# A change to a kernel

A Trainium2 kernel in raw Bass. Each change is traced through the code before it is run; then its result is given, and at the end why.

## The inputs

From the reference program:

~~~python
D_MODEL = 1024
BATCH = 1
SEQ = 256
DEPTH = 2
HEAD_DIM = 64
D_MIX = D_MODEL
HA = (D_MIX // 2) // (2 * HEAD_DIM)
HB = (D_MIX // 4) // HEAD_DIM
HC = (D_MIX // 4) // HEAD_DIM
WA = HA * 2 * HEAD_DIM
WB = HB * HEAD_DIM
WC = HC * HEAD_DIM
ROT_DIM = HEAD_DIM // 4
ROPE_THETA = 500000.0
Q_BLOCK = 128
LN_EPS = 1e-5
SUBLN_EPS = 1e-5
DEEPNORM_ALPHA = (2 * DEPTH) ** 0.25
DEEPNORM_BETA = (8 * DEPTH) ** -0.25
SPLIT_SIZES = (WA, WA, WA, WA, WB, WB, WB, HB, WB, WC, WC, WC, WC)
VALUE_SEGMENTS = (2, 6, 11)
D_IN = sum(SPLIT_SIZES)
SPLIT_POINTS = tuple(int(v) for v in np.cumsum(SPLIT_SIZES)[:-1])
DEPTH_2 = 1
ATTN_HEADS = 8
ATTN_HEAD_DIM = 64
ATTN_WIDTH = ATTN_HEADS * ATTN_HEAD_DIM
KV_RANK = 256
IDX_HEADS = 8
IDX_DIM = 64
TOPK_MAX = 256
ATTN_QBLOCK = 64
N_BUCKETS = 32
MAX_DISTANCE = 128
SSM_HEADS = 16
SSM_HEAD_DIM = 64
SSM_INNER = SSM_HEADS * SSM_HEAD_DIM
SSM_GROUPS = 2
SSM_STATE = 128
CONV_WIDTH = 4
CONV_CH = SSM_INNER + 2 * SSM_GROUPS * SSM_STATE
def setup_inputs(seed=0):
    out = dict(first_inputs(seed))
    for name, value in second_inputs(seed + 1).items():
        if name != "x":
            out[name + "_2"] = value
    return out
def setup_inputs(seed=0):
    import zlib
    import numpy as np
    out = dict(_drawn_inputs(seed))
    spreads = {}
    factors = {'b_forget': 34.08,
     'lambda_q1': 3.931,
     'lambda_q2': 2.789,
     'lambda_k2': 3.61,
     'subln_g': 8.0,
     'rel_bias_2': 2.773,
     'norm_mix_2': 3.179,
     'kv_norm_2': 8.0,
     'q_norm_2': 8.0,
     'k_norm_2': 8.0,
     'idx_k_ln_w_2': 6.594,
     'idx_k_ln_b_2': 8.0,
     'conv_b_2': 8.0,
     'd_skip_2': 176.645,
     'ssm_norm_2': 5.919,
     'b_router_2': 20.597,
     'b_gu_2': 31.398,
     'b_dn_2': 37.069,
     'norm_ffn_2': 3.932}
    for name, (base, spread) in spreads.items():
        noise = np.random.default_rng([zlib.crc32(name.encode()), seed]).standard_normal(out[name].shape)
        drawn = base * np.exp(spread * noise) if base else spread * noise
        out[name] = __import__('jax').numpy.asarray(drawn.astype(out[name].dtype))
    for name, factor in factors.items():
        out[name] = (out[name] * factor).astype(out[name].dtype)
    return out
~~~

## The kernel

This version passes the check below. Parts that the changes do not touch are left out, as marked.

~~~python
import math
from contextlib import ExitStack
import numpy as np
import concourse.bass as bass
from concourse import mybir
F32 = mybir.dt.float32
I32 = mybir.dt.int32
ALU = mybir.AluOpType
ACT = mybir.ActivationFunctionType
AX_X = mybir.AxisListType.X
P = 128
BIG = 1e30
RING = 4
BANKS = 7
CAP = 64
LN_EPS = 1e-5
RMS_EPS = 1e-6
HEAD = 64
def layer_lambda(layer):
    return 0.8 - 0.6 * math.exp(-0.3 * layer)
def constants(T):
    i = np.arange(P)
# ... lines 23 to 51 left out
    iota = np.tile(np.arange(CAP, dtype=f), (P, 1))
    return {
# ... lines 54 to 56 left out
        "strict_add": strict_add, "hot": hot, "iota": iota, "fold": np.tile(np.eye(HEAD, dtype=f), (2, 1)),
        "fold_ne": np.tile(np.eye(32, dtype=f), (4, 1)), "mod_sum": mod_sum, "before": up - np.eye(P, dtype=f),
    }
def mixer_moe_kernel(nc, a, out):
    T, D = a["x"].shape[1:]
    NB = T // P
    KC = D // P
    DEPTH = a["w_in"].shape[0]
    NE = a["w_gu_2"].shape[1]
    DE = a["w_dn_2"].shape[2]
    assert (T, D, NB, KC, DE) == (256, 1024, 2, 8, 1024)
    HA, HB, HC = 4, 4, 4
    AH, SH = 8, 16
    TOPK, TOPE = 64, 4
    alpha = (2 * DEPTH) ** 0.25
    W3 = 3 * P
    COLS = 528
    MAX_EXTRA = (TOPE * T - 1) // (CAP + 1)
    TOGETHER = 3
    assert MAX_EXTRA % TOGETHER == 0
    ctx = ExitStack()
    def sem(name):
        return ctx.enter_context(nc.semaphore(name))
    def sb(name, shape, dt=F32, where=ctx):
        return where.enter_context(nc.sbuf_tensor(name, shape, dt))
    consts = constants(T)
    FIRST_CONSTS = ("hot", "cos", "sin", "strict_neg", "strict_add")
# ... lines 84 to 88 left out
    def place_pack(pack, where):
        names, dram = packs[pack]
        tile = sb("k_first" if pack else "k_all", list(dram.shape), where=where)
        at = 0
        for n in names:
            w = consts[n].shape[1]
            K[n] = tile[:, at:at + w]
            at += w
        return tile
# ... lines 98 to 104 left out
    def add_rows(tile, name, source, n):
        rows_of[name] = (tile, vec_tiles[tile])
        row_loads.append((tile, vec_tiles[tile], n, source))
        vec_tiles[tile] += n
# ... lines 109 to 127 left out
    def vec(name, c=0, n=1):
        tile, at = rows_of[name]
        return vecs[:, tile, at + c:at + c + n]
# ... lines 131 to 153 left out
    ring = sb("ring", [P, RING, KC * COLS])
    psum = ctx.enter_context(nc.psum_tensor("psum", [P, BANKS + 1, 512], F32))
# ... lines 156 to 250 left out
    bias_dram = nc.dram_tensor("bias_scratch", (AH, P, 2 * T), F32)
    bias_rows = nc.dram_tensor("bias_rows", (AH, 2 * T), F32)
    forget_dram = nc.dram_tensor("forget_scratch", (HB, T), F32)
    decay_dram = nc.dram_tensor("decay_scratch", (SH, T), F32)
    slot_full = [sem(f"slot_full{i}") for i in range(RING)]
    bank_full = [sem(f"bank_full{i}") for i in range(BANKS)]
    bank_free = [sem(f"bank_free{i}") for i in range(BANKS)]
    events = {}
    def ev(name):
        if name not in events:
            events[name] = sem("e_" + name)
        return events[name]
    groups = []
    occupants, slot_of, use_of, taken_from = [], {}, {}, {}
    def group(name, w, a0, a1, after=None):
        if len(occupants) < RING:
            slot_of[name], use_of[name] = len(occupants), 0
        else:
            old = occupants[0] if after is None else after
            occupants.remove(old)
            slot_of[name], use_of[name], taken_from[name] = slot_of[old], use_of[old] + 1, old
        occupants.append(name)
        groups.append((name, w.rearrange("(k p) n -> p k n", p=P)[:, :, a0:a1]))
    FIRST_GROUPS = [("q", 0, 512), ("k", 512, 1024), ("cqk", 3076, 3588), ("bqk", 2048, 2560),
                    ("bvfg", 2560, 3076), ("va", 1024, 1536), ("cvg", 3588, 4100), ("ga", 1536, 2048)]
    DVE_ADA = (6, 7, 8, 9, 10, 11, 2)
    PE_ADA = (0, 1, 3, 4, 5)
    def ada_group(g, after=None):
        group(f"ada{g}", a["w_ada_2"][0], 512 * g, 512 * g + 512, after)
    def layer_group(l, n, after=None):
        name, a0, a1 = FIRST_GROUPS[n]
        group(f"{name}{l}", a["w_in"][l], a0, a1, after)
    def out_group(l, j, after=None):
        group(f"out{l}.{j}", a["w_out"][l], 512 * j, 512 * j + 512, after)
    for n in range(8):
        layer_group(0, n)
    for j in range(2):
        out_group(0, j)
        ada_group(DVE_ADA[j])
    layer_group(1, 0, after="ada6")
    ada_group(8, after="out0.0")
    ada_group(0, after="ada7")
    ada_group(1, after="out0.1")
    layer_group(1, 1, after="ada8")
    layer_group(1, 2, after="ada0")
    layer_group(1, 3, after="ada1")
    ada_group(9, after="q1")
    layer_group(1, 4, after="k1")
    ada_group(10, after="ada9")
    layer_group(1, 5, after="cqk1")
    layer_group(1, 6, after="ada10")
    ada_group(11, after="bqk1")
    ada_group(2, after="ada11")
    layer_group(1, 7, after="bvfg1")
    out_group(1, 0, after="va1")
    out_group(1, 1, after="cvg1")
    ada_group(3, after="ada2")
    ada_group(4, after="ga1")
    ada_group(5, after="out1.0")
    for name, a0, a1 in [("x0", 2376, 2888), ("x1", 2888, 3400), ("x2", 3400, 3912), ("dtg", 3912, 4440),
                         ("q2", 0, 512), ("kvqi", 512, 1024), ("qkwi", 1024, 1352),
                         ("z0", 1352, 1864), ("z1", 1864, 2376),
                         ("g1", 4440, 4952), ("g2", 4952, 5464), ("g3", 5464, 5976)]:
        if name == "g1":
            group("kvup", a["w_kv_up_2"][0], 0, 1024)
        group(name, a["w_in_2"][0], a0, a1)
    for j in range(2):
        group(f"so{j}", a["w_ssm_o_2"][0], 512 * j, 512 * j + 512)
    group("ao", a["w_attn_o_2"][0], 0, 1024)
    for j in range(2):
        group(f"wo{j}", a["w_out_2"][0], 512 * j, 512 * j + 512)
    place = {name: g for g, (name, _) in enumerate(groups)}
    NG = len(groups)
    def slot_view(slot, k, n):
        return ring[:, slot, 0:k * n].rearrange("p (k n) -> p k n", k=k)
    expert_slot = [slot_of[name] for name in occupants]
    slot_uses = {slot_of[name]: use_of[name] + 1 for name in occupants}
    w_gu = a["w_gu_2"][0].rearrange("e (p k) n -> e p k n", p=P)
    w_dn = a["w_dn_2"][0].rearrange("e (j p i) n -> e p j i n", j=2, p=P)
    PAIRS = NE // 2
    SIXES = (NE - 2) // 6
    SLOTS = 9
    KEPT = SLOTS
    def weight_slot(s):
        if s < RING:
            return ring[:, expert_slot[s], 0:4 * D], slot_full[expert_slot[s]], slot_uses[expert_slot[s]]
        if s == KEPT:
            return w_down_3[:, 3, :], ev("apart_in0"), 1
        tile = w_down_3[:, s - RING, :] if s < SLOTS - 2 else spare[:, :] if s == SLOTS - 2 else nine[:, :]
        return tile, ev(f"tile_full{s}"), 0
    def last_of_all(i, m):
        return isinstance(i, int) and 6 * i + m == NE - 1
    def expert_slot_of(i, m, j):
        if m is None:
            return j, len(range(j, 6 * NE - 1, SLOTS)) + i
        t = 6 * m + j
        if last_of_all(i, m):
            if j == 0:
                return KEPT, 0
            t -= 1
        return t % SLOTS, 4 * i + t // SLOTS
    banks = {}
    slot_last = {}
    def product(eng, name):
        b, n = banks[name]
        eng.wait_ge(bank_full[b], n + 1)
        return psum[:, b, :]
    def read_out(eng, name):
        b, n = banks[name]
        eng.wait_ge(bank_free[b], n + 1)
    def loop_bank(k):
        if k == 3:
            return BANKS
        return banks[("sum0", "sum1", "sum2", "", "ht00", "ht10", "ht11", "ht01")[k]][0]
    values_done = {}
    def flat(v):
        v = v[:, :, :] if len(v.shape) == 3 else v
        return v.rearrange("p a b -> p (a b)")
    def dt2(v):
        return v[:, :, :].rearrange("p b h -> p (b h)")
    def shaped(v, like):
        if len(like.shape) == 3:
            return v.rearrange("p (c t) -> p c t", c=like.shape[1])
        return v
    def row_exp(act, scores, h0, n, maxima, sums, c0, c1, s):
        for h in range(n):
            act.activation(scores[:, h, 0:P], scores[:, h, 0:P], ACT.Exp, bias=maxima[:, c0 + h:c0 + h + 1],
                           accum_out=sums[:, c0 + h:c0 + h + 1])
            ins = act.activation(scores[:, h, P:W3], scores[:, h, P:W3], ACT.Exp,
                                 bias=maxima[:, c1 + h:c1 + h + 1], accum_out=sums[:, c1 + h:c1 + h + 1])
        ins.then_inc(s, 1)
    N_BCAST = 13
    class Chain:
        def __init__(self, eng, name):
            self.eng, self.sem, self.count = eng, sem(name), {}
        def after(self, ins, s=None):
            s = self.sem if s is None else s
            ins.then_inc(s, 1)
            key = str(s)
            self.count[key] = self.count.get(key, 0) + 1
            self.eng.wait_ge(s, self.count[key])
        def free(self, ins, name):
            b, n = banks[name]
            ins.then_inc(bank_free[b], 1)
            self.eng.wait_ge(bank_free[b], n + 1)
    block = ctx.enter_context(nc.Block())
    @block.tensor
    def _(pe):
        def take(name):
            n = len(banks)
            banks[name] = (n % BANKS, n // BANKS)
            if n >= BANKS:
                pe.wait_ge(bank_free[n % BANKS], n // BANKS)
            return psum[:, n % BANKS, :]
        def full(mm, name):
            b, n = banks[name]
            mm.then_inc(bank_full[b], 1)
        def weights(name):
            pe.wait_ge(slot_full[slot_of[name]], 16 * (use_of[name] + 1))
            _, src = groups[place[name]]
            return slot_view(slot_of[name], src.shape[1], src.shape[2])
        def last_of(group_name, product):
            b, n = banks[product]
            slot_last[group_name] = (bank_full[b], n + 1)
        def features(name, w, src, c0, n, m=P, ready=None, y_ready=None, parts=None):
            bank = take(name)
            k_n = w.shape[1]
            ks = range(k_n) if y_ready is None else (4, 5, 6, 7, 0, 1, 2, 3)
            for c in range(n):
                for i, k in enumerate(ks):
                    if ready == 0 and c == 0 and i % 2 == 0:
                        read_out(pe, f"x{i}")
                    elif ready and c == 0 and i == 0:
                        pe.wait_ge(ev("h_first"), ready)
                    elif ready and c == 0 and (i == 1 or i % 2 == 0):
                        pe.wait_ge(ev("h_ready"), 4 * ready + i // 2 - 3)
                    if parts and c == 0 and i % 2 == 0:
                        pe.wait_ge(*parts[i // 2])
                    if y_ready is not None and c == 0 and i % 2 == 0:
                        pe.wait_ge(ev("y_ready"), 4 * y_ready + i // 2 + 1)
                    mm = pe.matmul(bank[0:m, c * T:(c + 1) * T], w[:, k, c0 + c * P:c0 + c * P + m],
                                   src[:, k, :], start=(i == 0), stop=(i == k_n - 1))
            full(mm, name)
        def tokens(name, w, src, blk, c0, n):
            bank = take(name)
            k_n = w.shape[1]
            for k in range(k_n):
                mm = pe.matmul(bank[:, 0:n], src[:, k, blk * P:(blk + 1) * P], w[:, k, c0:c0 + n],
                               start=(k == 0), stop=(k == k_n - 1))
            full(mm, name)
        def sum_chunks(name, src, ks, lhs):
            bank = take(name)
            for n, cs in enumerate(ks):
                for c in cs:
                    mm = pe.matmul(bank[:, n * T:(n + 1) * T], lhs, src[:, c, :],
                                   start=(c == cs[0]), stop=(c == cs[-1]))
            full(mm, name)
        def head_rows(name, q, qc, k, kc, half):
            bank = take(name)
            r = slice(half * HEAD, half * HEAD + HEAD)
            pe.matmul(bank[:, 0:P], q[r, qc, 0:P], k[r, kc, 0:P], start=True, stop=True)
            mm = pe.matmul(bank[:, P:W3], q[r, qc, P:T], k[r, kc, 0:T], start=True, stop=True)
            full(mm, name)
        def turn_rows(name, src):
            bank = take(name)
            for j in range(3):
                mm = pe.transpose(bank[:, j * P:(j + 1) * P], src[:, j * P:(j + 1) * P], ident[:, :])
            full(mm, name)
        def apply_values(bank, c, v, cols, wT, half=None):
            rows = slice(0, P) if half is None else slice(half * HEAD, half * HEAD + HEAD)
            pe.matmul(bank[rows, c * T:(c + 1) * T], v[:, 0, cols], wT[:, 0:T], start=True, stop=False)
            return pe.matmul(bank[rows, c * T + P:(c + 1) * T], v[:, 1, cols], wT[:, T:W3],
                             start=False, stop=True)
# ... lines 464 to 478 left out
        def square_sums_of(tag, cs):
            if cs[0] == 0:
                take(tag + "var")
            bank = psum[:, banks[tag + "var"][0], :]
            for c in cs:
                if c % 2 == 0:
                    pe.wait_ge(ev("sq_d"), 4 * norm_sums.n + c // 2 + 1)
                mm = pe.matmul(bank[:, 0:T], ones_d, wide[:, c, :], start=(c == 0), stop=(c == KC - 1))
            if cs[-1] == KC - 1:
                full(mm, tag + "var")
                norm_sums.n += 1
# ... lines 490 to 533 left out
        for b in range(NB):
            for c in range(KC):
# ... lines 536 to 538 left out
                mm = pe.transpose(x_banks[c // 2][:, at:at + P], x_in[:, b, c * P:(c + 1) * P], ident[:, :])
                if b == NB - 1 and c % 2:
                    full(mm, f"x{c - 1}")
        def late_constants():
# ... lines 543 to 554 left out
        def ada(n):
            for at in range(ada.at, ada.at + n):
# ... lines 557 to 560 left out
                for i in range(2):
                    for q in range(4):
                        k = 2 * q + i
                        mm = pe.matmul(psum[32 * q:32 * q + 32, BANKS, :], condT[:, k, 32 - g:64 - g], w[:, k, :],
                                       start=(g == 0 and i == 0), stop=(g == 5 and i == 1), skip_group_check=True)
                mm.then_inc(ev("ada"), 1)
                slot_last[f"ada{g}"] = (ev("ada"), at + 1)
            ada.at += n
        ada.at = 0
        def ada_parts():
            for n in (range(0, 3), range(3, 7))[ada_parts.l]:
                g, at = DVE_ADA[n], n - 3 * ada_parts.l
                if n == 0:
                    pe.wait_ge(ev("pick_row"), 1)
                pe.wait_ge(ev("mod_part"), n + 1)
                mm = pe.matmul(psum[32 * at:32 * at + 32, BANKS, :], pick_row[:, 32 - g:64 - g],
                               mod_part[:, at, :], start=False, stop=False, skip_group_check=True)
            mm.then_inc(ev("parts_used"), 1)
            ada_parts.l += 1
# ... lines 580 to 582 left out
        def turn_head(l, tag, h):
            pe.wait_ge(ev("w" + tag), 4 * l + h + 1)
            turn_rows(f"{l}.{tag}t{h}", sc[:, 2 * h, :] if tag == "a" else sf[:, h, :])
# ... lines 586 to 605 left out
        for l in range(DEPTH):
            L = f"{l}."
# ... lines 608 to 721 left out
        def narrow(name, w, c0):
            bank = take(name + "4")
            for k in range(KC):
                q = slice(32 * (k % 4), 32 * (k % 4) + 32)
                mm = pe.matmul(bank[q, 0:T], w[:, k, c0:c0 + 32], hT[:, k, :], start=(k < 4), stop=(k >= 4),
                               skip_group_check=True)
            full(mm, name + "4")
        def fold(name, c0, n):
            read_out(pe, name + "4")
            bank = take(name)
            for b in range(NB):
                mm = pe.matmul(bank[:, b * n:(b + 1) * n], quarters[:, b * P:(b + 1) * P],
                               K["fold_ne"][:, c0:c0 + n], start=True, stop=True)
            full(mm, name)
# ... lines 736 to 770 left out
        def square_sums(j, tag, ks):
            bank = take(f"{tag}{j}")
            mm = pe.matmul(bank[:, :], K["half"][:, :], wide[:, ks, :], start=True, stop=True)
            full(mm, f"{tag}{j}")
        def project_aside(p):
            if p < 2:
                w = weights("q2")
                features(f"q2.{p}", w, hT, 256 * p, 2)
                if p:
                    last_of("q2", "q2.1")
            elif p < 4:
                w = weights("kvqi")
                features(("kvl", "qi0")[p - 2], w, hT, 256 * (p - 2), 2)
                if p == 3:
                    last_of("kvqi", "qi0")
                    pe.wait_ge(ev("sq_q"), 1)
                    for j in range(2):
                        square_sums(j, "q2ms", slice(2 * j, 2 * j + 2))
            elif p == 4:
                features("qi1", weights("qkwi"), hT, 0, 2)
                pe.wait_ge(ev("sq_kv"), 1)
                sum_chunks("kvms", wide, [range(4, 6)], means[:, 2, :])
            elif p == 5:
                w = weights("qkwi")
                bank = take("ki")
# ... lines 796 to 827 left out
        def index_rows(h):
            name, r = f"is{h}", slice(h % 2 * HEAD, h % 2 * HEAD + HEAD)
            bank = take(name)
            pe.matmul(bank[:, 0:P], qi[r, h // 2, 0:P], ki[r, 0:P], start=True, stop=True)
            mm = pe.matmul(bank[:, P:W3], qi[r, h // 2, P:T], ki[r, 0:T], start=True, stop=True)
            full(mm, name)
# ... lines 834 to 868 left out
        def turn_2(h):
            pe.wait_ge(ev("w2"), h + 1)
            turn_rows(f"2.t{h}", sc2[:, h, :])
# ... lines 872 to 911 left out
        for j in range(2):
            w = weights(f"wo{j}")
            for i in range(2):
                features(f"wo{2 * j + i}", w, zg, 256 * i, 2, parts=None if (j, i) != (0, 0) else mixed)
                if j and not i:
                    square_sums_of("f.", range(0, 4))
            last_of(f"wo{j}", f"wo{2 * j + 1}")
        square_sums_of("f.", range(4, KC))
        def residual(k):
            b, j = k // 2, k % 2
            for i in range(4):
                mm = pe.matmul(psum[:, loop_bank(k), i * P:(i + 1) * P], xT[:, 4 * j + i, b * P:(b + 1) * P],
                               ident[:, :], start=(i == 0), stop=False, skip_group_check=True)
            mm.then_inc(ev("residual"), 1)
# ... lines 926 to 931 left out
        def router(c):
            q = slice(32 * (c % 4), 32 * (c % 4) + 32)
            return pe.matmul(psum[q, BANKS, 0:T], w_router[:, c, :], hT[:, c, :], start=(c < 4), stop=(c >= 4),
                             skip_group_check=True)
        def turn_tokens(c):
            for b in range(NB):
                name = f"ht{b}{c // 4}"
                mm = pe.transpose(psum[:, banks[name][0], c % 4 * P:c % 4 * P + P], hT[:, c, b * P:(b + 1) * P],
                                  ident[:, :])
                if c % 4 == 3:
                    full(mm, name)
# ... lines 943 to 959 left out
        def old_bank(b):
            pe.wait_ge(bank_free[b], len([1 for x, _ in banks.values() if x == b]))
        def bias(side):
            for part in range(2):
                r = slice(2 * NE * part, 2 * NE * part + 2 * NE)
                pe.matmul(psum[:, loop_bank(4 + part), :], bias_row[r, side, :, :].rearrange("p h s -> p (h s)"), b_gu[r, :],
                          start=True, stop=False, skip_group_check=True)
# ... lines 967 to 986 left out
        M = MAX_EXTRA
        def gather(width, first_bank=4):
            for part in range(2):
                for j in range(4):
                    c = 4 * part + j
                    for b in range(NB):
                        mm = pe.matmul(psum[:, loop_bank(first_bank + part), j * P:j * P + width * CAP], h_tok[:, b, c * P:(c + 1) * P],
                                       pick[:, b, 0:width, :], start=(b == 0), stop=(b == NB - 1))
                mm.then_inc(ev("gathered"), 1)
        def add_up(side, last=False):
            for b in range(NB):
                for half in range(2):
                    r = slice(half * CAP, (half + 1) * CAP)
                    mm = pe.matmul(psum[:, loop_bank(2 * b + half), :], putT[r, side, b * P:(b + 1) * P], o_slot[r, :],
                                   start=False, stop=False, skip_group_check=True)
                    if last:
                        mm.then_inc(ev("rows_added"), 1)
            if not last:
                mm.then_inc(ev("added"), 1)
        def gate_up(tile, side, parts, k):
            w = tile.rearrange("p (k n) -> p k n", k=2)[:, k % 2, :]
            for part in parts:
                for half in range(2):
                    c0 = part * DE + half * 512
                    mm = pe.matmul(psum[half * CAP:(half + 1) * CAP, loop_bank(4 + part), :], hg[:, k, side, :],
                                   w[:, c0:c0 + 512], start=False, stop=(k == KC - 1), skip_group_check=True)
            return mm
        def put(side):
            for b in range(NB):
                mm = pe.transpose(psum[:, loop_bank(7), b * P:(b + 1) * P],
                                  pick_gate[:, side, b, :, :].rearrange("p i s -> p (i s)"), ident[:, :])
            mm.then_inc(ev("turned"), 1)
        def todo_list(j):
            if j == 1:
                pe.wait_ge(ev("passes"), 1)
                mm = pe.matmul(psum[0:NE, loop_bank(6), 0:1], up_ones[0:NE, 0:NE], passes[:, 1:2], start=True, stop=True)
                mm.then_inc(ev("todo_sum"), 1)
            if j == 2:
                pe.wait_ge(ev("passes"), 2)
                pe.matmul(psum[0:1, loop_bank(6), 0:M], up_ones[0:NE, P:P + 1], passes[:, 4:4 + M], start=True, stop=True)
                pe.matmul(psum[0:1, loop_bank(6), M:2 * M], passes[:, 1:2], passes[:, 4:4 + M], start=True, stop=True)
                mm = pe.matmul(psum[0:1, loop_bank(6), 2 * M:2 * M + 1], passes[:, 1:2], up_ones[0:NE, P:P + 1],
                               start=True, stop=True)
                mm.then_inc(ev("todo_sum"), 1)
        def turn_gates():
            for b in range(NB):
                for half in range(2):
                    pe.matmul(psum[half * HEAD:half * HEAD + NE, loop_bank(7), T + b * P:T + (b + 1) * P],
                              rt[:, 1, b, :], ident[:, :], start=True, stop=True)
        def down_bias():
            pe.wait_ge(ev("b_dn"), 2)
            pe.wait_ge(ev("gateT"), 2)
            for b in range(NB):
                for half in range(2):
                    r = slice(half * HEAD, half * HEAD + NE)
                    pe.matmul(psum[:, loop_bank(2 * b + half), :], gateT[r, b * P:(b + 1) * P], b_dn[r, :],
                              start=False, stop=False, skip_group_check=True)
        def expert(n, side, i, m, before, first=False, gather_after=None, bias_next=None, biased=False):
            if not biased:
                bias(side)
            for j in range(4):
                slot, use = expert_slot_of(i, m, j)
                tile, loaded, uses = weight_slot(slot)
                last_tile = j == 3 and m is not None and last_of_all(i, m)
                if last_tile:
                    pe.wait_ge(ev("apart_in1"), 32)
                    gate_up(tile, side, (0, 1), 6)
                pe.wait_ge(loaded, 16 * use + 16 * (uses + 1))
                if first and j != 1:
                    pe.wait_ge(ev("hg"), 1 if j == 0 else 2)
                if j < 3:
                    for k in (2 * j, 2 * j + 1):
                        mm = gate_up(tile, side, (0, 1), k)
                    mm.then_inc(ev("gu_used"), 1)
                else:
                    for part in range(2):
                        for k in (7,) if last_tile else (6, 7):
                            mm = gate_up(tile, side, (part,), k)
                        mm.then_inc(ev("gu_done"), 1)
                if j == 0 and not first:
                    pe.wait_ge(ev("o_slot"), n)
                    put(side)
                if first:
                    todo_list(j)
                if j == 2 and first:
                    pe.wait_ge(ev("gates"), 1)
                    turn_gates()
# ... lines 1074 to 1084 left out
            if gather_after is not None:
                pe.wait_ge(ev("picked"), gather_after)
                gather(2)
            elif bias_next is not None:
                bias(bias_next)
            pe.wait_ge(ev("putT"), n + 1)
            pe.wait_ge(ev("hiddenT"), n + 1)
            for j in range(2):
                slot, use = expert_slot_of(i, m, 4 + j)
                tile, loaded, uses = weight_slot(slot)
                pe.wait_ge(loaded, 16 * use + 16 * (uses + 1))
                for c in range(4):
                    k = 4 * j + c
                    for half in range(2):
                        c0 = c * D + half * 512
                        mm = pe.matmul(psum[half * CAP:(half + 1) * CAP, loop_bank(7), :], hiddenT[:, c, j * CAP:(j + 1) * CAP],
                                       tile[:, c0:c0 + 512], start=(k == 0), stop=(k == KC - 1))
                mm.then_inc(ev(f"down_done{j}"), 1)
        for k in (6, 7):
            old_bank(loop_bank(k))
        for b in (0, 1):
            for j in (0, 1):
                read_out(pe, f"ht{b}{j}")
        pe.wait_ge(ev("picked"), 1)
        gather(2, 6)
        expert(0, 0, 0, 0, None, first=True, biased=True, bias_next=1)
        expert(1, 1, 0, 1, 0, gather_after=2, biased=True)
        with nc.Fori(0, SIXES - 1, engines=[mybir.EngineType.PE], hint_back_edge=True) as i:
            for q in range(3):
                pe.wait_ge(ev("hg"), 6 * i + 2 * q + 4)
                expert(6 * i + 2 * q + 2, 0, i, 2 * q + 2, 1, bias_next=1)
                expert(6 * i + 2 * q + 3, 1, i, 2 * q + 3, 0, gather_after=3 * i + q + 3, biased=True)
        for q in range(3):
            i = SIXES - 1
            pe.wait_ge(ev("hg"), 6 * i + 2 * q + 4)
            expert(6 * i + 2 * q + 2, 0, i, 2 * q + 2, 1, bias_next=1)
            expert(6 * i + 2 * q + 3, 1, i, 2 * q + 3, 0, gather_after=3 * i + q + 3 if q < 2 else None, biased=True)
        pe.wait_ge(ev("o_slot"), NE)
        add_up(1, last=True)
        extra = pe.value_load(todo[0:1, 2 * M:2 * M + 1], min_val=0, max_val=M)
        with pe.Fori(0, M, TOGETHER) as first:
            with pe.If(extra > first):
                with pe.Fori(first, first + TOGETHER) as i:
                    pe.wait_ge(ev("picked"), i + PAIRS + 1)
                    gather(1)
                    pe.wait_ge(ev("hg"), 2 * i + 2 * PAIRS + 2)
                    expert(i + NE, 0, i, None, None)
                    pe.wait_ge(ev("o_slot"), i + NE + 1)
                    add_up(0)
            pe.nop()
    @block.sync
    def _(sp):
        sp.dma_start(const_tiles[False][:, 0:P], packs[False][1][:, 0:P]).then_inc(ev("ident_in"), 16)
        for b in range(NB):
            sp.dma_start(x_in[:, b, :], a["x"][0, b * P:(b + 1) * P, :]).then_inc(ev(f"apart_in{b}"), 16)
        for g, (name, src) in enumerate(groups):
            slot = slot_of[name]
            if name in taken_from:
                sp.wait_ge(*slot_last[taken_from[name]])
            sp.dma_start(slot_view(slot, src.shape[1], src.shape[2]), src).then_inc(slot_full[slot], 16)
            if g == 1:
                sp.dma_start(const_tiles[False][:, P:], packs[False][1][:, P:]).then_inc(ev("const_in"), 16)
                sp.dma_start(const_tiles[True][:, :], packs[True][1][:, :]).then_inc(ev("const_in"), 16)
            if name == "kvup":
                sp.wait_ge(ev("bias_out"), 32)
                sp.wait_ge(ev("decay_exponent"), 12)
                for qb in range(NB):
                    width = (qb + 1) * P
                    src = bass.AP(tensor=bias_dram[:, :, :].tensor, offset=T - 1 - qb * P,
                                  ap=[[2 * T - 1, P], [P * 2 * T, AH], [1, width]])
                    dst = bm[:, :, 0:P] if qb == 0 else bm[:, :, P:W3]
                    sp.dma_start(dst, src).then_inc(ev("bias_in"), 16)
        def load(i, m, e, j):
            slot, _ = expert_slot_of(i, m, j)
            tile, loaded, _ = weight_slot(slot)
            if j < 4:
                src = w_gu[bass.ds(e, 1), :, 2 * j:2 * j + 2, :]
                k = 2
            else:
                src = w_dn[bass.ds(e, 1), :, j - 4, :, :]
                k = 4
            dst, src = tile.rearrange("p (k n) -> p k n", k=k), src.rearrange("e p k n -> (e p) k n")
            if j == 3 and m is not None and last_of_all(i, m):
                sp.dma_start(dst[:, 0, :], src[:, 0, :]).then_inc(ev("apart_in1"), 16)
                sp.dma_start(dst[:, 1, :], src[:, 1, :]).then_inc(loaded, 16)
            else:
                sp.dma_start(dst, src).then_inc(loaded, 16)
        def load_after(i, m, n, j):
            late = last_of_all(i, m)
            if j == late:
                sp.wait_ge(ev("gu_done"), 2 * n - 2)
            elif j < 3 + late:
                sp.wait_ge(ev(f"down_done{j - 1 - late}"), n - 1)
            else:
                sp.wait_ge(ev("gu_used"), 3 * n + j - 5 - late)
            load(i, m, n, j)
        for j in range(2):
            sp.wait_ge(*slot_last[occupants[j]])
            load(0, 0, 0, j)
        sp.wait_ge(ev("mixed"), 4)
        load(0, 0, 0, 4)
        load(0, 0, 0, 5)
        load(0, 1, 1, 0)
        load(SIXES - 1, 7, NE - 1, 0)
        for j in range(2, 4):
            sp.wait_ge(*slot_last[occupants[j]])
            load(0, 0, 0, j)
        product(sp, "ht11")
        load(0, 1, 1, 1)
        sp.wait_ge(ev("residual"), 4)
        load(0, 1, 1, 2)
        for j in range(3, 6):
            load_after(0, 1, 1, j)
        with sp.Fori(0, SIXES - 1) as i:
            for m in range(2, 8):
                for j in range(6):
                    load_after(i, m, 6 * i + m, j)
        i = SIXES - 1
        for m in range(2, 8):
            for j in range(last_of_all(i, m), 6):
                load_after(i, m, 6 * i + m, j)
        sp.wait_ge(ev("todo"), 1)
        extra = sp.value_load(todo[0:1, 2 * MAX_EXTRA:2 * MAX_EXTRA + 1], min_val=0, max_val=MAX_EXTRA)
        with sp.Fori(0, MAX_EXTRA, TOGETHER) as first:
            with sp.If(extra > first):
                with sp.Fori(first, first + TOGETHER) as i:
                    e = sp.value_load(todo[0:1, bass.ds(i, 1)], min_val=0, max_val=NE - 1)
                    sp.wait_ge(ev("down_done1"), i + NE)
                    for j in range(6):
                        load(i, None, e, j)
            sp.nop()
        for b in range(NB):
            for j in range(2):
                sp.wait_ge(ev("out_rows"), 2 * b + j + 1)
                sp.dma_start(out[0, b * P:(b + 1) * P, 512 * j:512 * j + 512], h_tok[:, b, 512 * j:512 * j + 512])\
                    .then_inc(ev("out_done"), 16)
        sp.wait_ge(ev("out_done"), 32 * NB)
    @block.gpsimd
    def _(pool):
        for tile, at, n, src in row_loads[2:]:
            pool.dma_start(vec_rows[at:at + n, tile, :], src).then_inc(ev("rows_in"), 16)
        for at, src in twice:
            for half in range(2):
                pool.dma_start(vec_rows[at:at + 1, 1, half * HEAD:(half + 1) * HEAD], src)\
                    .then_inc(ev("rows_in"), 16)
        alike = [(lam_in[:, i, :], a[n].rearrange("l d -> (l d)")) for i, n in
                 enumerate(("lambda_q1", "lambda_k1", "lambda_q2", "lambda_k2"))]
        alike += [(b_forget[:, :], a["b_forget"].rearrange("l h -> (l h)")), (dt_bias[:, :], a["dt_bias_2"][0]),
                  (a_log[:, :], a["a_log_2"][0]), (b_router[:, :], a["b_router_2"][0])]
        for dst, src in alike:
            pool.dma_start(dst, src.partition_broadcast(P)).then_inc(ev("bcast_in"), 16)
        for half in range(2):
            src = a["d_skip_2"][0].rearrange("(c two) -> two c", two=2)[half]
            with nc.allow_non_contiguous_dma(reason="16 numbers"):
                pool.dma_start(d_skip[half * HEAD:(half + 1) * HEAD, :], src.partition_broadcast(HEAD))\
                    .then_inc(ev("bcast_in"), 16)
        pool.dma_start(rel_bias[:, :], a["rel_bias_2"]).then_inc(ev("bcast_in"), 16)
        pool.wait_ge(ev("mod_clear"), 1)
        pool.dma_start(mod_rows[0:12, :], a["b_ada_2"].rearrange("o (g n) -> (o g) n", g=12))\
            .then_inc(ev("bcast_in"), 16)
        pool.dma_start(w_router[:, :, :], a["w_router_2"][0].rearrange("(k p) n -> p k n", p=P))\
            .then_inc(ev("bcast_in"), 16)
        read_out(pool, "bias")
        pool.dma_start(bias_rows[:, :], biasrev[:, :]).then_inc(ev("bias_out"), 16)
        pool.wait_ge(ev("bias_out"), 16)
        pool.dma_start(bias_dram[:, :, :], bias_rows[:, :].rearrange("h (o j) -> h o j", o=1)
                       .broadcast_to([AH, P, 2 * T])).then_inc(ev("bias_out"), 16)
        for half in range(2):
            pool.dma_start(b_dn[half * HEAD:half * HEAD + NE, :], a["b_dn_2"][0][:, 512 * half:512 * half + 512])\
                .then_inc(ev("b_dn_in"), 16)
        pool.wait_ge(ev("sq_y"), 1)
        for c in (0, 4):
            pool.tensor_tensor(wide[:, c:c + 2, :], wide[:, c:c + 2, :], wide[:, c + 2:c + 4, :], ALU.add)\
                .then_inc(ev("sq_y"), 1)
        product(pool, "o2.1")
        for part in range(2):
            for half in range(2):
                r0, c0 = (2 * part + half) * NE, part * DE + half * 512
                pool.dma_start(b_gu[r0:r0 + NE, :], a["b_gu_2"][0][:, c0:c0 + 512]).then_inc(ev("b_gu_in"), 16)
    @block.scalar
    def _(act):
        ch = Chain(act, "act_done")
        def f(out_, in_, func, s=None, **kw):
            ch.after(act.activation(out_, in_, func, **kw), s)
        def read(name, out_, func=ACT.Copy, cols=slice(0, 512), rows=slice(0, P), last=True, **kw):
            ins = act.activation(out_, shaped(product(act, name)[rows, cols], out_), func, **kw)
            if last:
                ch.free(ins, name)
            else:
                ch.after(ins)
        for tile, at, n, src in row_loads[:2]:
            act.dma_start(vec_rows[at:at + n, tile, :], src).then_inc(ev("ln_in"), 16)
        norms = [0]
        def rstd(name, out_, eps_col, s=None, cols=slice(0, 512)):
            read(name, out_, ACT.Ln, cols=cols, bias=eps[:, eps_col:eps_col + 1])
            f(out_, out_, ACT.Exp, s, scale=-0.5)
        def exp_table():
            act.preload_act_table_set("natural_log_exp_and_others")
        def norm(tag, centred, scale, shift, dst, e, squared=False, then_square=False, pairs=4):
            n = norms[0]
            norms[0] += 1
            if not squared:
                exp_table()
            for j in range(0 if squared else 4):
                r = slice(2 * j, 2 * j + 2)
                if centred is True:
                    act.wait_ge(ev("centred"), 4 * centrings[0] + j + 1)
                elif centred is not None:
                    read_out(act, centred[j])
                act.activation(wide[:, r, :], xT[:, r, :], ACT.Square).then_inc(ev("sq_d"), 1)
            centrings[0] += centred is True
            rstd(tag + "var", stat[:, :], e, ev("rstd"), cols=slice(0, T))
            for j in range(pairs):
# ... lines 1298 to 1305 left out
                ins.then_inc(ev("h_ready"), 1)
                if then_square and j:
                    square(n, j - 1)
            if then_square:
                square(n, 3)
            act.wait_ge(ev("h_ready"), 4 * n + pairs)
        def square(n, j):
            r = slice(2 * j, 2 * j + 2)
            act.wait_ge(ev("h_ready"), 4 * n + j + 1)
            act.activation(wide[:, r, :], xT[:, r, :], ACT.Square).then_inc(ev("sq_d"), 1)
# ... lines 1316 to 1331 left out
        for l in range(DEPTH):
            L = f"{l}."
            def turned(tag, h):
                n = h - 2 if tag == "a" or h >= 2 else h + 2
                if tag == "f" or h >= 2:
                    act.wait_ge(*values_done[(L + ("a" if tag == "a" or h < 2 else "f"), n)])
                read(f"{L}{tag}t{h}", probT[:, h % 2, :], cols=slice(0, W3))
# ... lines 1339 to 1409 left out
        def conv_silu(i):
            for c in (2 * i, 2 * i + 1):
                act.wait_ge(ev("conv"), c + 1)
                ins = act.activation(xbcs[:, c, :], xbcs[:, c, :], ACT.Silu, bias=vec("conv_b", c))
            if i == 5:
                ins.then_inc(ev("xs"), 1)
# ... lines 1416 to 1438 left out
        for n in range(4):
            A = A_first[:, 4 * n:4 * n + 4, :] if n < 3 else A_late
# ... lines 1441 to 1443 left out
        def read_aside(p):
            if p < 2:
                read(f"q2.{p}", q2[:, 2 * p:2 * p + 2, :])
                if p:
                    f(wide[:, 0:4, :], q2[:, :, :], ACT.Square, ev("sq_q"))
            elif p == 2:
                read("kvl", kvl[:, :, :])
                f(wide[:, 4:6, :], kvl[:, :, :], ACT.Square, ev("sq_kv"))
            elif p == 3:
                read("qi0", qi[:, 0:2, :], scale=HEAD ** -0.5)
                for j in range(2):
                    rstd(f"q2ms{j}", wide[:, 2 * j:2 * j + 2, :], 1, ev("rstd_q"))
            elif p == 4:
                read("qi1", qi[:, 2:4, :], scale=HEAD ** -0.5)
                rstd("kvms", stat[:, :], 1, ev("rstd_kv"), cols=slice(0, T))
            elif p == 5:
                read("ki", ki[:, :], cols=slice(0, T))
                product(act, "dt")
                read("wi4", quarters[:, :], cols=slice(0, T))
            elif p == 6:
                read("z0", zg[:, 0:2, :])
                read("wi", wi[:, :, :], cols=slice(0, 2 * AH), scale=AH ** -0.5)
# ... lines 1466 to 1516 left out
        def rows_of_tokens(b, j):
            by_row = h_tok[:, b, :].rearrange("p (c q) -> p q c", c=KC)
            read(f"ht{b}{j}", by_row[:, HEAD * j:HEAD * j + HEAD, :])
# ... lines 1520 to 1526 left out
        def gathered(n, width=2, first_bank=4):
            for part in range(2):
                act.wait_ge(ev("gathered"), n + part)
                bank = psum[:, loop_bank(first_bank + part), :].rearrange("p (k e s) -> p k e s", k=4, e=2)
                act.activation(hg[:, 4 * part:4 * part + 4, 0:width, :], bank[:, :, 0:width, :], ACT.Copy)\
                    .then_inc(ev("hg"), 1)
        def expert(n, side, gather_after=None):
            act.wait_ge(ev("turned"), n + 1)
            act.activation(putT[:, side, :], psum[:, loop_bank(7), 0:T], ACT.Copy).then_inc(ev("putT"), 1)
            act.wait_ge(ev("g_in"), n + 1)
            act.activation(gu[:, 0, :], gu[:, 0, :], ACT.Silu, scale=1.702).then_inc(ev("g_silu"), 1)
            act.wait_ge(ev("hidden_turned"), n + 1)
            act.activation(hiddenT[:, :, :], psum[:, loop_bank(6), :].rearrange("p (i s) -> p i s", i=4), ACT.Copy)\
                .then_inc(ev("hiddenT"), 1)
            if gather_after is not None:
                gathered(gather_after)
# ... lines 1543 to 1570 left out
    def _(dve):
        ch = Chain(dve, "dve_done")
        def tt(out_, x, y, op, s=None):
            ch.after(dve.tensor_tensor(out_, x, y, op), s)
        def ts(out_, x, s1, s2, op0, op1=None, s=None, **kw):
            ins = dve.tensor_scalar(out_, x, s1, s2, op0, op1, **kw) if op1 is not None else \
                dve.tensor_scalar(out_, x, s1, None, op0, **kw)
            ch.after(ins, s)
        def stt(out_, x, scalar, y, op0, op1, s=None, **kw):
            ch.after(dve.scalar_tensor_tensor(out_, x, scalar, y, op0, op1, **kw), s)
        def over(v, n):
            return v.rearrange("p (o m) -> p o m", o=1).broadcast_to([v.shape[0], n, v.shape[1]])
# ... lines 1583 to 1633 left out
        for l in range(DEPTH):
            for i in range(2):
                r = slice(l * HEAD, (l + 1) * HEAD)
                last = l == DEPTH - 1 and i == 1
                stt(small[:, :], lam_in[:, 2 * i, r], 1.0, lam_in[:, 2 * i + 1, r], ALU.mult, ALU.mult,
                    ev("lam_sum") if last else None, accum_out=lam[:, 2 * l + i:2 * l + i + 1])
# ... lines 1640 to 1645 left out
        def maxima(src, n, cols, c0, c1, s):
            ch.after(dve.tensor_reduce(cols[:, c0:c0 + n], src[:, 0:n, 0:P], AX_X, ALU.max))
            ch.after(dve.tensor_reduce(cols[:, c1:c1 + n], src[:, 0:n, P:W3], AX_X, ALU.max))
            ts(cols[:, c0:c1 + n], cols[:, c0:c1 + n], -1.0, None, ALU.mult, s=s)
        PARTS = ((slice(0, P), 0), (slice(P, W3), 1))
# ... lines 1651 to 1664 left out
        for l in range(DEPTH):
            L = f"{l}."
            for j in range(4):
# ... lines 1668 to 1671 left out
                tt(qk[:, r, :], qk[:, r, :], wide[:, 0:2, :], ALU.add, ev("rope"))
                if l == 1 and j % 2:
                    ada_part(3 + j // 2)
            for i in range(2 * HA):
# ... lines 1676 to 1684 left out
            def weigh_a(h):
                for cols, q in PARTS:
                    r1, r2 = 16 + 8 * q + 2 * h, 32 + 8 * q + 2 * h + 1
                    ts(sc[:, 2 * h + 1, cols], sc[:, 2 * h + 1, cols], small[:, r2:r2 + 1], None, ALU.mult)
                    stt(sc[:, 2 * h, cols], sc[:, 2 * h, cols], small[:, r1:r1 + 1], sc[:, 2 * h + 1, cols],
                        ALU.mult, ALU.add, ev("wa") if q else None)
# ... lines 1691 to 1744 left out
            for j in range(4):
                if l == 0 and j == 2:
                    ada_part(2)
                name = f"{L}out{j}"
                ins = dve.scalar_tensor_tensor(flat(xT[:, 2 * j:2 * j + 2, :]), flat(hT[:, 2 * j:2 * j + 2, :]),
                                               alpha, product(dve, name), ALU.mult, ALU.add)
                if l == DEPTH - 1 and j in (1, 2):
                    ch.after(ins)
                    ins = dve.tensor_tensor(wide[:, 0:2, :], xT[:, 0:2, :] if j == 1 else wide[:, 0:2, :],
# ... lines 1754 to 1806 left out
        def aside(p):
            if p == 4:
                dve.wait_ge(ev("rstd_q"), 2)
                stt(flat(q2), flat(q2), vec("q_norm_2"), flat(wide[:, 0:4, :]), ALU.mult, ALU.mult, ev("qk2"))
            if p == 5:
                dve.wait_ge(ev("rstd_kv"), 1)
                for c in range(2):
                    stt(kvl[:, c, :], kvl[:, c, :], vec("kv_norm", c), stat[:, :], ALU.mult, ALU.mult, ev("kvl"))
            if p == 7:
                ch.free(dve.tensor_tensor(ki[:, :], ki[:, :], product(dve, "kimean")[:, 0:T], ALU.subtract), "kimean")
                ch.after(dve.tensor_copy(sink[:, :], ki[:, 0:1]), ev("ki_centred"))
        def decay_in(h):
            dve.wait_ge(ev(f"decay_rows{h // 4}"), 16)
            A, d = A_first[:, h, :] if h < 12 else A_late[:, h - 12, :], decay[:, h % 4, :]
            if h >= 4:
                dve.wait_ge(*values_done[("ssm", h - 4)])
            col = K["col_mask"][:, 0:P]
            stt(d[:, 0:P], A[:, 0:P], neg_acum[:, 0, h:h + 1], col, ALU.add, ALU.add)
            ts(d[:, P:T], A[:, P:T], neg_acum[:, 2, h:h + 1], None, ALU.add)
            stt(d[:, T:W3], A[:, P:T], neg_acum[:, 1, h:h + 1], col, ALU.add, ALU.add, ev("decay_exponent"))
# ... lines 1827 to 1866 left out
        def top_sum(scores, work, gt, eq, kth, count, need, k):
            ts(gt, scores, kth, 0.0, ALU.is_gt, ALU.add, accum_out=count)
            ts(eq, scores, kth, None, ALU.is_equal)
            ch.after(dve.tensor_tensor_scan(work, eq, eq, 0.0, ALU.add, ALU.max))
            ts(need, count, -1.0, float(k), ALU.mult, ALU.add)
            stt(work, work, need, eq, ALU.is_le, ALU.mult)
            tt(work, work, gt, ALU.add)
# ... lines 1874 to 1928 left out
        def bias_slots(side, e):
            row = K["fold"][:, :].rearrange("p (h e) -> p h e", h=2)[:, :, bass.ds(e, 1)]
            return dve.tensor_copy(bias_row[:, side, :, :], row.broadcast_to([P, 2, CAP]))
# ... lines 1932 to 1951 left out
        def pick_only(side, b, col):
            return dve.tensor_scalar(pick[:, b, side, :], K["iota"][:, :], pos_at[:, b, bass.ds(col, 1)], None,
                                     ALU.is_equal)
        def pick_with_gate(side, b, e, col):
            return dve.tensor_scalar(pick_gate[:, side, b, :, :], over(K["iota"][:, :], 2),
                                     pos_at[:, b, bass.ds(col, 1)], rt[:, 1, b, bass.ds(e, 1)],
                                     ALU.is_equal, ALU.mult)
        def pick_slots(side, e, col):
            bias_slots(side, e)
            for b in range(NB):
                pick_only(side, b, col)
                ins = pick_with_gate(side, b, e, col)
            return ins
# ... lines 1965 to 1986 left out
        M = MAX_EXTRA
# ... lines 1988 to 1999 left out
        def expert(n):
            dve.wait_ge(ev("gu_done"), 2 * n + 1)
            dve.tensor_scalar(gu[:, 0, :], psum[:, loop_bank(4), :], 7.0, None, ALU.min).then_inc(ev("g_in"), 1)
            dve.wait_ge(ev("gu_done"), 2 * n + 2)
            dve.tensor_scalar(gu[:, 1, :], psum[:, loop_bank(5), :], 7.0, -7.0, ALU.min, ALU.max).then_inc(ev("u_in"), 1)
            dve.wait_ge(ev("u_in"), n + 1)
            dve.wait_ge(ev("g_silu"), n + 1)
            apart = lambda v: v.rearrange("s (p i) -> s p i", i=4)
            dve.scalar_tensor_tensor(hidden[:, :].rearrange("s (i p) -> s p i", i=4), apart(gu[:, 1, :]), 1.0,
                                     apart(gu[:, 0, :]), ALU.add, ALU.mult).then_inc(ev("hidden"), 1)
            dve.wait_ge(ev("down_done1"), n + 1)
            dve.tensor_tensor(o_slot[:, :], psum[:, loop_bank(7), :], gain_rows[:, :], ALU.mult).then_inc(ev("o_slot"), 1)
        def pair(n, last=False):
            expert(n)
            if not last:
                dve.wait_ge(ev("turned"), n + 2)
                pick_slots(0, n + 2, n + 2)
                pick_slots(1, n + 3, n + 3).then_inc(ev("picked"), 1)
            expert(n + 1)
# ... lines 2019 to 2033 left out
_INS = ["x", "ln_in_g", "ln_in_b", "w_in", "b_forget", "lambda_q1", "lambda_k1", "lambda_q2", "lambda_k2", "subln_g",
# ... lines 2035 to 2038 left out
def kernel(**inputs):
# ... lines 2040 to 2045 left out
    for name in _INS:
        arr = _np.ascontiguousarray(inputs[name])
        arrays[f"in_{name}"] = arr
        aps[name] = nc.dram_tensor(f"in_{name}", arr.shape, _mybir.dt.from_np(arr.dtype), kind="ExternalInput").ap()
    out = nc.dram_tensor("out", inputs["x"].shape, _mybir.dt.float32, kind="ExternalOutput").ap()
# ... lines 2051 to 2054 left out
~~~

## The check

Each version is built for the chip and then run in the instruction-level simulator with its race detector on. The run must end, and the outputs must be finite and agree with the reference within bounds. A version can fail by a data race, a semaphore race, a deadlock, NaN or inf, wrong values, a read of memory that it has not written, or a refusal by the build. The simulator fills memory that was never written with NaN and refuses most reads of bytes that still belong to an earlier tile.

## Change 1, to the kernel above

~~~diff
--- before.py
+++ after.py
@@ -338,14 +338,16 @@
             return w_down_3[:, 3, :], ev("apart_in0"), 1
         tile = w_down_3[:, s - RING, :] if s < SLOTS - 2 else spare[:, :] if s == SLOTS - 2 else nine[:, :]
         return tile, ev(f"tile_full{s}"), 0
+    def kept_passed(i):
+        return isinstance(i, int) and i == SIXES - 1
     def last_of_all(i, m):
         return isinstance(i, int) and 6 * i + m == NE - 1
     def expert_slot_of(i, m, j):
         if m is None:
             return j, len(range(j, 6 * NE - 1, SLOTS)) + i
         t = 6 * m + j
-        if last_of_all(i, m):
-            if j == 0:
+        if kept_passed(i):
+            if (m, j) == (2, 0):
                 return KEPT, 0
             t -= 1
         return t % SLOTS, 4 * i + t // SLOTS
@@ -1170,8 +1172,10 @@
             else:
                 sp.dma_start(dst, src).then_inc(loaded, 16)
         def load_after(i, m, n, j):
-            late = last_of_all(i, m)
-            if j == late:
+            late = kept_passed(i) and 6 * m + j < 6 * 2 + SLOTS + 1
+            if late and j == 0:
+                sp.wait_ge(ev("gu_used"), 3 * n - 3)
+            elif j == late:
                 sp.wait_ge(ev("gu_done"), 2 * n - 2)
             elif j < 3 + late:
                 sp.wait_ge(ev(f"down_done{j - 1 - late}"), n - 1)
@@ -1185,7 +1189,7 @@
         load(0, 0, 0, 4)
         load(0, 0, 0, 5)
         load(0, 1, 1, 0)
-        load(SIXES - 1, 7, NE - 1, 0)
+        load(SIXES - 1, 2, NE - 6, 0)
         for j in range(2, 4):
             sp.wait_ge(*slot_last[occupants[j]])
             load(0, 0, 0, j)
@@ -1201,7 +1205,7 @@
                     load_after(i, m, 6 * i + m, j)
         i = SIXES - 1
         for m in range(2, 8):
-            for j in range(last_of_all(i, m), 6):
+            for j in range(m == 2, 6):
                 load_after(i, m, 6 * i + m, j)
         sp.wait_ge(ev("todo"), 1)
         extra = sp.value_load(todo[0:1, 2 * MAX_EXTRA:2 * MAX_EXTRA + 1], min_val=0, max_val=MAX_EXTRA)
~~~

### Trace

1. The hunks in order.
   - A new helper `kept_passed(i)` is true only for a Python int equal to `SIXES - 1`.
   - `expert_slot_of` now gives the `KEPT` slot to (m, j) = (2, 0) of the last six. Every other tile of that six takes `t - 1`, where before only the last expert did. This touches slot and use numbers on both PE and SP.
   - `load_after` has a new `late`, plus a new branch waiting on `gu_used >= 3n - 3`. It touches `gu_used`, `gu_done`, `down_done0` and `down_done1`.
   - The early load into `w_down_3[:, 3, :]` (semaphore `apart_in0`) now fetches expert `NE - 6` instead of `NE - 1`.
   - The last Python load loop skips j = 0 at m = 2 instead of at m = 7.

2. Numbering. The value of NE is not printed, but the passing code needs `6 * (SIXES - 1) + 7 == NE - 1`, so NE = 6*SIXES + 2 and NE - 6 = 6*(SIXES - 1) + 2. The kept tile is therefore tile 0 of exactly the expert with i = SIXES - 1, m = 2. NE = 32 and SIXES = 5 serve as the example, so i = 4 and the expert is 26. A tile's raw number is r = 6n + j. In the plain numbering its ordinal is r, its slot r % 9 and its use r // 9, because 36 is 4 * 9.

3. Do slots and uses stay continuous across the shift? Expert 25 ends at r = 155: slot 2, use 17. Tile (26, 0) is kept. Tile (26, 1) has t = 12 + 1 - 1 = 12, giving slot 3 and use 16 + 1 = 17, which is ordinal 156. Tile (27, 0) has t = 17: slot 8, use 17, ordinal 161. Tile (31, 5) has t = 46: slot 1, use 21, ordinal 190 = 9*21 + 1. No ordinal is skipped or doubled. Before the change, experts 26 to 30 used t and expert 31 used t - 1 after its kept tile, so the total was also 191. PE and SP both call `expert_slot_of` with the same Python i and m, so they agree.

4. Who occupied each slot nine ordinals earlier? For the last six the tile r has ordinal r - 1, so its predecessor has ordinal r - 10. If r - 10 < 156, the predecessor is raw r - 10. Otherwise it is raw r - 9, since it is shifted itself. The boundary r < 166 is 144 + 6m + j < 166, that is 6m + j < 22. The code has `6 * m + j < 6 * 2 + SLOTS + 1`, which is 22, so the boundary agrees.

5. The late waits by hand, with `late` equal to True (1):
   - (26, 1): predecessor raw 147 = (24, 3). `j == late` waits `gu_done >= 50`. Expert 24 brings it to 2*25 = 50.
   - (26, 2): raw 148 = (24, 4). `down_done0 >= 25`, which is expert 24's down tile 0.
   - (26, 3): raw 149 = (24, 5). `j < 3 + late` holds, so `down_done1 >= 25`.
   - (26, 4): raw 150 = (25, 0). `gu_used >= 78 + 4 - 5 - 1 = 76` = 3*25 + 1.
   - (26, 5): raw 151 = (25, 1). `gu_used >= 77`.
   - (27, 0): raw 152 = (25, 2). The new branch waits `gu_used >= 3*27 - 3 = 78` = 3*25 + 3.
   - (27, 1): raw 153 = (25, 3). `gu_done >= 52` = 2*26.
   - (27, 2) and (27, 3): (25, 4) and (25, 5). `down_done0` and `down_done1 >= 26`.
   Each threshold is met by exactly the increment that ends the predecessor's reads.

6. Does the return to the plain formula hold? (27, 4) has 6m + j = 22, so late is False. Its ordinal is 165 and its predecessor ordinal 156 = (26, 1). The wait is `gu_used >= 81 + 4 - 5 = 80` = 3*26 + 2, after tiles 0 and 1 of expert 26. The kept tile 0 also executes `mm.then_inc(ev("gu_used"), 1)`, since j < 3 does not look at the slot, so the count stays three per expert. (27, 5) gives 81, its predecessor (26, 2). (28, 0) is raw 168, predecessor raw 159 = (26, 3), `gu_done >= 54` = 2*27. (28, 1) waits `down_done0 >= 27`, expert 26. At the end, (31, 0) waits `gu_done >= 60` for (29, 3); (31, 3) waits `gu_used >= 91` for (30, 0); (31, 5) waits `gu_used >= 93` for (30, 2).

7. Does the matmul increment cover all earlier reads of the tile? The increment sits on the last matmul of the tile, and the Trainium skill's tensor engine page says MATMULs start and complete in program order. A reload therefore cannot overtake a read.

8. Is the split last tile still consistent? `load` still splits (31, 3) through `last_of_all`, with half on `apart_in1` and half on the slot semaphore. PE takes k = 6 after `apart_in1 >= 32` and k = 7 after the slot wait. Its slot is (42 + 3 - 1) % 9 = 8 with use 16 + 4 = 20 on both sides. (31, 0) now has t = 41, slot 5, and is loaded by the last loop, since `range(m == 2, 6)` starts at 0 for m = 7. At m = 2 it is range(True, 6), which runs from 1 because a bool is a valid index.

9. The kept bytes. `load(SIXES - 1, 2, NE - 6, 0)` sits at the same point of the SP stream as the old kept load, so its relation to earlier readers of `w_down_3` and to the first `apart_in0` increment is unaltered. Size and layout are those of any j = 0 tile. PE at (26, 0) gets use 0 and uses 1, hence `apart_in0 >= 32`: 16 from `x_in` block 0 and 16 from this load. Slots 4 to 6 use indices 0 to 2 of `w_down_3`, so index 3 receives no other ring load in the expert phase.

10. Can `kept_passed` fire elsewhere? Experts 0 and 1 pass i = 0, while SIXES - 1 is 4. The Fori variable is rejected by `isinstance(i, int)`, the same test that steers `last_of_all`, so `late` is False there. `j == False` holds at j = 0 and the plain waits remain.

11. Deadlock? SP issues in order. Its new waits around (26, 1) to (27, 3) need progress of experts 24 and 25 only, whose tiles were all issued before. From (27, 4) on they need tiles at least nine ordinals back. For the shared slot semaphores, each reload comes after PE waited for the preceding load's full count, so no two in-flight loads fill one wait.

12. The extra passes use `len(range(j, 6 * NE - 1, SLOTS)) + i`. For slot 1 that is range(1, 191, 9) = 22 uses, and the last main use was 21, so the next is 22. For slot 3 it is 21, after a last use of 20 (ordinal 183). The first load waits `down_done1 >= NE`, after expert 31. The omitted PE `expert` lines are not judged; the printed lines fix the slot and wait arithmetic.

13. Weighing. No fault was found. The riskiest new access is the (27, 0) load into slot 8, closed by `sp.wait_ge(ev("gu_used"), 3 * n - 3)`. The boundary at (27, 4) is closed by the constant 22. The forecast is that the version passes.

Verdict before the run: it passes the check (chance of passing: 95 in 100).

### Result

The version passed the check.

## Why change 1 passed

A near version failed with a data race:

~~~text
RaceCondition: Single-core race (core 0)
WRITE(ring) without proper synchronization with prior op READ(ring) which is PE instruction #3484, but this WRITE is only synchronized with PE instructions through #3481. The current op is SDMA packets on HWDGE queue of SP (qSPDynamicHW) engines 0,1,2,3,4,5,6,7,8,9,10,11,12,13,14,15 (#223 on engine 0).
Prior Instruction I-2944 :  PE Matmult wait:S[slot_full2]>=496 out=[dt.float32@psum_set+1024:[[4096, 64], [1, 512]]] in=[dt.float32@ring_set+8448:[[16896, 128], [1, 512]], dt.float32@hg_set+256:[[1024, 128], [1, 64]]] start_tensor_calc=False stop_tensor_calc=False tile_size=(128, 64) tile_position=(0, 0) 
[cut]
~~~

From that version to this one:

~~~diff
--- before.py
+++ after.py
@@ -1173,5 +1173,5 @@
                 sp.dma_start(dst, src).then_inc(loaded, 16)
         def load_after(i, m, n, j):
-            late = kept_passed(i)
+            late = kept_passed(i) and 6 * m + j < 6 * 2 + SLOTS + 1
             if late and j == 0:
                 sp.wait_ge(ev("gu_used"), 3 * n - 3)
~~~

The danger is the reload of ring slots across the renumbering. A tile of the last six follows its slot's previous holder by ten raw tiles while that holder predates the kept tile, and by nine afterwards.

`6 * m + j < 6 * 2 + SLOTS + 1` puts the switch at 22, that is at m = 3, j = 4. With NE = 32 (not printed), (27, 4) overwrites the slot of (26, 1). It now waits `gu_used` >= 81 + 4 - 5 = 80 = 3*26 + 2, which is reached after tile 1 of expert 26.

The near version had `late = kept_passed(i)`, so the same load waited for only 79. That count is met by tile 0, before tile 1 is read.

Its message fits. The read is `ring_set+8448`, which is physical slot 2 (2 * 4224). `hg_set+256` is k = 2 on side 0, the start of a j = 1 tile of an even expert. The write was ordered only through #3481 against a read at #3484. Its `slot_full2`>=496 is 16 * 31. Following `group` through the printed list gives `expert_slot` = [0, 3, 1, 2], so physical slot 2 is expert slot 3, and it has 13 earlier uses. That leaves use 17, which is ordinal 9 * 17 + 3 = 156, the tile (26, 1). The gap from #3481 to #3484 also fits: #3481 is the last matmul of tile 0, the two transposes of `put` follow, and then comes the first matmul of tile 1. The load that overwrites this tile is (27, 4).

The deciding rule comes from the code and the message: a reload must be ordered after the last read of the tile it replaces, in this kernel by a wait for the last increment of that tile or for that of a later matmul.

The trace in hindsight. The forecast was right. Steps 4 and 6 decided it: the boundary 22, and (27, 4) waiting for 80 because its predecessor is (26, 1). The near version's race is the shortfall to 79 at that point. Recounted: 78 at (27, 0), 54 at (28, 0), 91 and 93 at (31, 3) and (31, 5), 191 ordinals and 22 uses of slot 1 all hold. Step 2 takes NE = 32 as an example; the value is not printed. Step 12 leaves the omitted PE `expert` lines unjudged. The pass settles, for the simulator, that the early kept load and the extra passes raise no fault in the run made. The chip is not run.

To carry over. When one tile is taken out of a rotating slot sequence, find each later tile's previous holder on both sides of the removal, and check that the wait formula changes back at exactly the tile whose holder is itself renumbered.
